# A change to a kernel

A Trainium2 kernel in raw Bass. Each change is traced through the code before it is run; then its result is given, and at the end why.

## The inputs

From the reference program:

~~~python
D_MODEL = 1024
BATCH = 1
SEQ = 256
DEPTH = 2
HEAD_DIM = 64
ROPE_DIM = HEAD_DIM // 4
ROPE_THETA = 500000.0
NORM_EPS = 1e-6
NEG = -1e30
BAND_BLOCK = 128
MAX_POS_OFFSET = 4096
NSA_HEADS = D_MODEL // HEAD_DIM
NSA_KV_HEADS = 4
NSA_GROUP = NSA_HEADS // NSA_KV_HEADS
CMP_BLOCK = 32
CMP_STRIDE = 16
CMP_HIDDEN = 4 * HEAD_DIM
SEL_BLOCK = 64
SEL_TOPN = 8
FORCE_SCORE = 1e4
WIN = 512
NSA_Q_CHUNK = 64
NSA_IN = NSA_HEADS * HEAD_DIM + 6 * NSA_KV_HEADS * HEAD_DIM + 3 * NSA_HEADS
DIL_PATTERNS = ((128, 1), (512, 4), (2048, 16))
N_DIL = len(DIL_PATTERNS)
DIL_HEADS = D_MODEL // HEAD_DIM
DIL_IN = N_DIL * 3 * DIL_HEADS * HEAD_DIM
D_FF = ((8 * D_MODEL + 3 * 256 - 1) // (3 * 256)) * 256
N_NSA_LAYERS = (DEPTH + 1) // 2
N_DIL_LAYERS = DEPTH // 2
kernel_name = 'hybrid_nsa_dilated_swiglu_trunk'
_drawn_inputs = setup_inputs
def setup_inputs(seed: int = 0) -> dict:
    key = jax.random.key(seed)
    ks = jax.random.split(key, 20)
    f32 = jnp.float32
    def nrm(k, shape, fan_in):
        return jax.random.normal(k, shape, f32) * (fan_in ** -0.5)
    def gain(k, shape):
        return 1.0 + 0.02 * jax.random.normal(k, shape, f32)
    nA, nB = N_NSA_LAYERS, N_DIL_LAYERS
    x = jax.random.normal(ks[0], (BATCH, SEQ, D_MODEL), f32)
    positions = (jax.random.randint(ks[1], (BATCH, 1), 0, MAX_POS_OFFSET, jnp.int32)
                 + jnp.arange(SEQ, dtype=jnp.int32)[None, :])
    return {
        'x': x,
        'positions': positions,
        'norm_mix_pre': gain(ks[2], (DEPTH, D_MODEL)),
        'norm_mix_post': gain(ks[3], (DEPTH, D_MODEL)),
        'norm_ffn_pre': gain(ks[4], (DEPTH, D_MODEL)),
        'norm_ffn_post': gain(ks[5], (DEPTH, D_MODEL)),
        'ffn_w_gu': nrm(ks[6], (DEPTH, D_MODEL, 2 * D_FF), D_MODEL),
        'ffn_w_down': nrm(ks[7], (DEPTH, D_FF, D_MODEL), D_FF),
        'nsa_w_in': nrm(ks[8], (nA, D_MODEL, NSA_IN), D_MODEL),
        'nsa_cmp_pos': 0.1 * jax.random.normal(ks[9], (nA, CMP_BLOCK, HEAD_DIM), f32),
        'nsa_cmp_wk1': nrm(ks[10], (nA, CMP_BLOCK * HEAD_DIM, CMP_HIDDEN), CMP_BLOCK * HEAD_DIM),
        'nsa_cmp_wk2': nrm(ks[11], (nA, CMP_HIDDEN, HEAD_DIM), CMP_HIDDEN),
        'nsa_cmp_wv1': nrm(ks[12], (nA, CMP_BLOCK * HEAD_DIM, CMP_HIDDEN), CMP_BLOCK * HEAD_DIM),
        'nsa_cmp_wv2': nrm(ks[13], (nA, CMP_HIDDEN, HEAD_DIM), CMP_HIDDEN),
        'nsa_w_o': nrm(ks[14], (nA, NSA_HEADS * HEAD_DIM, D_MODEL), NSA_HEADS * HEAD_DIM),
        'dil_w_in': nrm(ks[15], (nB, D_MODEL, DIL_IN), D_MODEL),
        'dil_w_o': nrm(ks[16], (nB, DIL_HEADS * HEAD_DIM, D_MODEL), DIL_HEADS * HEAD_DIM),
    }
def setup_inputs(seed=0):
    import zlib
    import numpy as np
    out = dict(_drawn_inputs(seed))
    spreads = {}
    factors = {'norm_ffn_post': 3.511}
    for name, (base, spread) in spreads.items():
        noise = np.random.default_rng([zlib.crc32(name.encode()), seed]).standard_normal(out[name].shape)
        drawn = base * np.exp(spread * noise) if base else spread * noise
        out[name] = __import__('jax').numpy.asarray(drawn.astype(out[name].dtype))
    for name, factor in factors.items():
        out[name] = (out[name] * factor).astype(out[name].dtype)
    return out
~~~

## The kernel

This version passes the check below. Parts that the changes do not touch are left out, as marked.

~~~python
from contextlib import ExitStack
import numpy as np
import concourse.bass as bass
from concourse import mybir
ALU = mybir.AluOpType
ACT = mybir.ActivationFunctionType
AX = mybir.AxisListType.X
F32 = mybir.dt.float32
F32R = mybir.dt.float32r
BF16 = mybir.dt.bfloat16
I32 = mybir.dt.int32
P = 128
D = 1024
S = 256
MT = S // P
KT = D // P
DH = 64
H = D // DH
HK = 4
G = H // HK
FF = 2816
FJ = FF // 256
EPS = 1e-6
NEG = -1e30
SCALE = DH ** -0.5
ROT = DH // 4
THETA = 500000.0
CMP, STRIDE = 32, 16
NC = (S - CMP) // STRIDE + 1
PIECE = 2048
RAW = 2
RING = 6
U_NSA = MT * H
AHEAD = 3
# ... lines 35 to 40 stand in the diff
N_DIL = N_FFN0 + FFN_PIECES
N_DILO = N_DIL + 36
N_FFN1 = N_DILO + 4
N_END = N_FFN1 + FFN_PIECES
class Piece:
    def __init__(self, n0, it=0):
        self.n0, self.it = n0, it
    def __add__(self, k):
        return Piece(self.n0 + k, self.it)
    @property
    def slot(self):
        return self.n0 % RING
    @property
    def raw(self):
        return self.n0 % RAW
    def loaded(self):
        return self.it * (16 * RING // RAW) + 16 * (self.n0 // RAW + 1)
    @property
    def woven(self):
        for first in (N_FFN0, N_FFN1):
            k = self.n0 - first
            if 0 <= k < FFN_PIECES - 1:
                return k < 2 or (k - 2) % 3 < 2
# ... lines 64 to 71 left out
def build(nc, x, positions, norm_mix_pre, norm_mix_post, norm_ffn_pre, norm_ffn_post, ffn_w_gu,
# ... lines 73 to 75 left out
    with ctx:
        place = [(int(nc.sbuf_base) + 31) // 32 * 32]
        def sb(name, shape, dt=F32, at=None):
            size = int(np.prod(shape[1:])) * mybir.dt.size(dt)
            if at is None:
                at = place[0]
                place[0] = (at + size + 31) // 32 * 32
            assert at + size <= nc.sbuf_usable_end, name
            return nc.alloc_sbuf_tensor_at(name, shape, dt, offset=at)
# ... lines 85 to 91 left out
        h = sb("h", [P, MT, D])
        at_tmp = zone(MT * D * 4)
        tmp = sb("tmp", [P, MT, D], at=at_tmp)
# ... lines 95 to 98 left out
        at_gp = zone(D * 4)
        g_post = sb("g_post", [P, D], at=at_gp)
# ... lines 101 to 123 left out
        hs = sb("hs", [P, MT, 256], at=at_a + 2048)
        k_z = sb("k_z", [P, 2, 2, HK, S], at=at_a + 16384)
        at_s = zone(10240)
        p_t = sb("p_t", [P, 4, 512], at=at_s)
        st_hi = sb("st_hi", [P, 512], F32R, at=at_s)
        st_lo = sb("st_lo", [P, 512], F32R, at=at_s + 2048)
        stage_rot = sb("stage_rot", [P, MT, 512], at=at_s)
        stage_dil = sb("stage_dil", [P, MT, 512], at=at_s)
        at_m = zone(2048)
        mask_dil = sb("mask_dil", [P, MT, 512], BF16, at=at_m)
        hid_v = sb("hid_v", [P, 2 * HK, G, 16], at=at_m)
        p_cmp = sb("p_cmp", [P, MT, H, 16], at=at_m)
        mask_nsa = sb("mask_nsa", [P, 2 * P], BF16)
        ident = sb("ident", [P, P])
        mask_c = sb("mask_c", [P, MT, 16])
        valid_c = sb("valid_c", [P, MT, 16])
        bd_mask = sb("bd_mask", [64, G])
        cos2 = sb("cos2", [P, MT, ROT])
        sin2 = sb("sin2", [P, MT, ROT])
        g_t = sb("g_t", [P, 48])
        inv_f = sb("inv_f", [P, ROT // 2])
        kc_bd = sb("kc_bd", [P, HK, 32])
        gates = sb("gates", [P, MT, 48])
# ... lines 147 to 153 stand in the diff
        rl = sb("rl", [P, 4, 2])
        mx_c = sb("mx_c", [P, MT, H])
        l_c = sb("l_c", [P, MT, H])
        pos_i = sb("pos_i", [P, MT], I32, at=at_a + 8192)
        pos_f = sb("pos_f", [P, MT], at=at_a + 8256)
        ang = sb("ang", [P, MT, 8], at=at_a + 8320)
        turns = sb("turns", [P, MT, 8], at=at_a + 8448)
        half_pi = sb("half_pi", [P, MT, 8], at=at_a + 8576)
        rope_a = sb("rope_a", [P, 8, ROT], at=at_s + 8192)
        rope_b = sb("rope_b", [P, 8, ROT], at=at_s + 8704)
        ps = ctx.enter_context(nc.psum_tensor("ps", [P, 8, 512], F32))
        def bank(b, off=0, n=512):
            return ps[:, b, off:off + n]
        def xt_bank(b, m, half):
            return {0: 4 + 2 * m + half, 2: 4 + m + 2 * half}.get(b, 6 + half)
        def xt_views(b, m, half, kt, dst):
            b_xt = xt_bank(b, m, half)
            return bank(b_xt, P * (kt % 4), P), dst[:, kt, m * P:(m + 1) * P]
        def unit_nsa(u):
            return u // 4 * 2 + u % 2, u // 2 % 2
        def ffn_order(j, m):
            return 2 * m + j if isinstance(j, int) and j < 2 else j * 2 + m
        def gu_bank(j, m):
# ... lines 177 to 181 left out
        def proj_bank(c, m, first):
            return (6, 5)[m] if first and c == 1 else m
        def pair_units(hg, t):
            return 16 * hg + 2 * t, 16 * hg + 2 * t + 1
        def ot_bank(hg, jq):
            return 5 + jq if hg == 0 else 7 - 2 * jq
        def ot_views(hg, jq, dst):
            return (view(ps, ot_bank(hg, jq) * 512, [[S, 2], [P, 2], [1, P]]),
                    view(dst, (4 * hg + 2 * jq) * S, [[S, 2], [1, 2], [2, P]]))
        def sem(name):
            return ctx.enter_context(nc.semaphore(name))
        raw_loaded = [[sem(f"raw_loaded{i}_{k}") for k in range(2)] for i in range(RAW)]
        hi_ready, lo_ready, piece_used = sem("hi_ready"), sem("lo_ready"), sem("piece_used")
        x_loaded = [sem(f"x_loaded{m}") for m in range(MT)]
        rows_loaded, pos_loaded, w2_loaded = sem("rows_loaded"), sem("pos_loaded"), sem("w2_loaded")
        gw_loaded, out_stored = sem("gw_loaded"), sem("out_stored")
        gp_loaded = [sem(f"gp_loaded{i}") for i in range(4)]
        ident_ready, masks_ready = sem("ident_ready"), sem("masks_ready")
        dilmask_ready, rope_ready = sem("dilmask_ready"), sem("rope_ready")
        angles_ready = sem("angles_ready")
        pool_step, dve_step = sem("pool_step"), sem("dve_step")
        rows_t, gt_ready = sem("rows_t"), sem("gt_ready")
        gw_hi_ready, gw_ready = sem("gw_hi_ready"), sem("gw_ready")
# ... lines 205 to 211 stand in the diff
        xt_psum = [sem(f"xt_psum{b}") for b in range(4)]
        xt_hi_ready = [sem(f"xt_hi_ready{b}") for b in range(4)]
        xt_ready = [sem(f"xt_ready{b}") for b in range(4)]
        proj_done = [sem(f"proj_done{i}") for i in range(2)]
        proj_out = [sem(f"proj_out{i}") for i in range(2)]
        roped = [sem(f"roped{i}") for i in range(2)]
        turned = [sem(f"turned{i}") for i in range(2)]
        turn_out = [sem(f"turn_out{i}") for i in range(2)]
        rope_parts = sem("rope_parts")
        pair_act, pair_dve = sem("pair_act"), sem("pair_dve")
        tb_f_ready, tb_hi_ready, tb_ready = sem("tb_f_ready"), sem("tb_hi_ready"), sem("tb_ready")
        gate_zero, gate_sum, gate_copied = sem("gate_zero"), sem("gate_sum"), sem("gate_copied")
        gate_turned, gate_exp = sem("gate_turned"), sem("gate_exp")
        hid_sum, hid_exp, hid_ready = sem("hid_sum"), sem("hid_exp"), sem("hid_ready")
        kc_sum, kc_out, vc_out = sem("kc_sum"), sem("kc_out"), sem("vc_out")
        hid_psum, hid_out = sem("hid_psum"), sem("hid_out")
        sc_sum, sc_ready, pc_exp, pc_ready = sem("sc_sum"), sem("sc_ready"), sem("pc_exp"), sem("pc_ready")
        pct_psum, pct_out = sem("pct_psum"), sem("pct_out")
        scores = [sem(f"scores{i}") for i in range(2)]
        masked = [sem(f"masked{i}") for i in range(2)]
        expd = [sem(f"expd{i}") for i in range(2)]
        normed = [sem(f"normed{i}") for i in range(2)]
        pt_psum = [sem(f"pt_psum{i}") for i in range(2)]
# ... lines 235 to 246 left out
        def _(sp):
            def load(pc, *parts):
                for k, (src, c, dims) in enumerate(parts):
                    if pc.n0 >= RAW and not (pc.woven and k):
                        sp.wait_ge(lo_ready, pc.halves(2 if pc.woven else k + 1) - 2 * RAW)
                    sp.dma_start(view(w_raw, pc.raw * PIECE + c, dims), src)\
# ... lines 253 to 260 left out
            def x_load(m):
                sp.dma_start(h[:, m, :], x[0, m * P:(m + 1) * P, :]).then_inc(x_loaded[m], 16)
# ... lines 263 to 265 left out
            sp.dma_start(gw_raw[:, :, 0:48], nsa_w_in[0].rearrange("(k p) c -> p k c", p=P)[:, :, 2560:2608])\
              .then_inc(gw_loaded, 16)
            sp.dma_start(pos_i[:, :], bass.AP(positions.tensor, 0, [[1, P], [P, 2]]),
                         allow_slow_non_contiguous=True).then_inc(pos_loaded, 16)
            chunk(Piece(N_SEL), w_in, 1536)
            for dst, w in ((w2k[:, :, 0, :], nsa_cmp_wk2), (w2k[:, :, 1, :], nsa_cmp_wk2), (w2v[:, :, :], nsa_cmp_wv2)):
                sp.dma_start(dst, w[0].rearrange("(k p) d -> p k d", p=P)).then_inc(w2_loaded, 16)
# ... lines 273 to 285 left out
            def ffn_loads(n0, layer):
# ... lines 287 to 289 left out
                    for half in range(2):
                        load(pc + half, *[(gu[:, 4 * half:4 * half + 4, s, bass.ds(j * 256, 256)], 256 * s,
                                           [[512, 4], [1, 256]]) for s in range(2)])
                def dn_load(pc, j):
                    load(pc, *[(dn[:, bass.ds(j * 2 + k, 1), :], D * k, [[D, 1], [1, D]]) for k in range(2)])
                def step(pc, j):
                    gu_load(pc, j)
                    dn_load(pc + 2, j - 1)
                gu_load(Piece(n0), 0)
                step(Piece(n0 + 2), 1)
                with sp.Fori(0, (FJ - 3) // 2) as it:
                    for s in range(2):
                        step(Piece(n0 + 5 + 3 * s, it), it * 2 + (2 + s))
                step(Piece(n0 + 3 * FJ - 4), FJ - 1)
                dn_load(Piece(n0 + FFN_PIECES - 1), FJ - 1)
            out_proj(N_NSAO, nsa_w_o)
            ffn_loads(N_FFN0, 0)
            for hg in range(2):
                with sp.Fori(0, 3) as pat:
                    for t in range(3):
                        chunk(Piece(N_DIL + 18 * hg + 2 * t, pat), dil_w_in[0],
                              pat * (3 * D) + (t * D + hg * 512))
            out_proj(N_DILO, dil_w_o)
# ... lines 313 to 319 stand in the diff
        @block.gpsimd
        def _(pool):
            done = [0]
            def link(ins):
                done[0] += 1
                ins.then_inc(pool_step, 1)
                pool.wait_ge(pool_step, done[0])
            link(pool.memset(ident[:, :], 0.0))
            pool.affine_select(out=ident[:, :], in_=ident[:, :], compare_op=ALU.not_equal, fill=1.0,
                               base=0, pattern=[[-1, P]], channel_multiplier=1).then_inc(ident_ready, 1)
            pool.memset(gw_raw[:, :, 48:P], 0.0).then_inc(gate_zero, 1)
            for i in range(ROT // 2):
                f = float(np.float32(THETA) ** np.float32(-2.0 * i / ROT))
                ins = pool.memset(inv_f[:, i:i + 1], f)
            ins.then_inc(rope_ready, 1)
            link(pool.memset(mask_nsa[:, :], 0.0))
            pool.affine_select(out=mask_nsa[:, P:2 * P], in_=mask_nsa[:, P:2 * P], compare_op=ALU.is_ge,
                               fill=-NEG, base=0, pattern=[[-1, P]], channel_multiplier=1)\
                .then_inc(masks_ready, 1)
            for t, good, bad in ((mask_c, 0.0, NEG), (valid_c, 1.0, 0.0)):
                link(pool.memset(t[:, :, :], good))
                pool.affine_select(out=t[:, :, :], in_=t[:, :, :], compare_op=ALU.is_ge, fill=bad,
                                   base=-(CMP - 1), pattern=[[P, MT], [-STRIDE, 16]],
# ... lines 343 to 348 left out
                                    base=0, pattern=[[-16, G]], channel_multiplier=1))
            pool.affine_select(out=bd_mask[:, :], in_=bd_mask[:, :], compare_op=ALU.is_ge, fill=0.0,
                               base=15, pattern=[[16, G]], channel_multiplier=-1).then_inc(masks_ready, 1)
            def post_gain(b, w, layer):
                pool.dma_start(g_post[:, :], bass.AP(w.tensor, layer * D, [[0, P], [1, D]]))\
                    .then_inc(gp_loaded[b - 1], 16)
            pool.wait_ge(kc_sum, 1)
            post_gain(1, norm_mix_post, 0)
            pool.wait_ge(pct_psum, 2)
            link(pool.memset(mask_dil[:, :, 0:256], 0.0))
            link(pool.memset(mask_dil[:, :, 256:512], -NEG))
            for m in range(MT):
                p0 = mask_dil[:, m, 0:256].rearrange("p (b q) -> p b q", b=2)
                link(pool.affine_select(out=p0, in_=p0, compare_op=ALU.is_ge, fill=-NEG,
                                        base=m, pattern=[[-1, 2], [-2, P]], channel_multiplier=2))
                link(pool.affine_select(out=p0, in_=p0, compare_op=ALU.is_ge, fill=-NEG,
                                        base=128 - m, pattern=[[1, 2], [2, P]], channel_multiplier=-2))
            for c, step in ((256, 2), (384, 8)):
                pd = mask_dil[:, 0, c:c + P]
                for d in range(0, P, step):
                    link(pool.affine_select(out=pd, in_=pd, compare_op=ALU.not_equal, fill=0.0,
                                            base=-d, pattern=[[-1, P]], channel_multiplier=1))
            link(pool.tensor_copy(mask_dil[:, 1, 256:512], mask_dil[:, 0, 256:512]))
# ... lines 372 to 382 stand in the diff
            def split(n, halves=(0, 1)):
                if isinstance(n, int):
                    n = Piece(n)
                if n.n0 >= N_END:
                    return
                for k in halves:
                    act.wait_ge(raw_loaded[n.raw][k], n.loaded())
                    if k == 0:
                        if n.woven:
                            act.wait_ge(raw_loaded[n.raw][1], n.loaded())
                        if n.n0 >= RING or not isinstance(n.it, int):
                            act.wait_ge(piece_used, n.used() - RING)
                    c = 1024 * k
                    act.activation(w_hi[:, n.slot, c:c + 1024], w_raw[:, n.raw, c:c + 1024], ACT.Copy)\
                       .then_inc(hi_ready, 1)
            def xt_out(b, m, half, gain):
                act.wait_ge(xt_psum[b], 2 * m + half + 1)
                for k in range(4):
                    kt = 4 * half + k
                    src, dst = xt_views(b, m, half, kt, xt_hi)
                    ins = act.activation(dst, src, ACT.Copy, scale=g_t[:, 8 * gain + kt:8 * gain + kt + 1])
                ins.then_inc(xt_hi_ready[b], 1)
            def h_squares(b, m):
                act.activation(tmp[:, m, :], h[:, m, :], ACT.Square, accum_out=ssq[:, m:m + 1])\
# ... lines 407 to 429 left out
            def proj_evac(dsts):
# ... lines 431 to 435 left out
                for dst, src in dsts(m):
                    ins = act.activation(dst, src, ACT.Copy, scale=rs[:, m:m + 1])
# ... lines 438 to 443 left out
            def turn_evac(parts):
                act.wait_ge(turned[0], tv[0] + 1)
                for dst, src, *scale in parts:
                    ins = act.activation(dst, src, ACT.Copy, scale=scale[0] if scale else 1.0)
# ... lines 448 to 453 left out
            def quads(b):
                return bank(b).rearrange("p (a t) -> p a t", a=4)
# ... lines 456 to 478 left out
            kv_sel = lambda m: [twice(stage_nsa, m, 0), (v_nsa[:, 0, m, :], bank(m, 256, 256))]
            kv_win = lambda m: [twice(stage_nsa, m, 0), (v_nsa[:, 1, m, :], bank(m, 256, 256))]
# ... lines 481 to 484 left out
            for m in range(MT):
                ins = act.activation(gates[:, m, :], bank(3, 256 + 48 * m, 48), ACT.Copy,
# ... lines 487 to 505 left out
            for kv, b in enumerate((3, 6)):
                act.wait_ge(hid_sum, kv + 1)
                r = slice(64 * kv, 64 * kv + 64)
# ... lines 509 to 511 left out
            q_rows = lambda m: [(stage_nsa[:, m, :], bank(m)), (stage_rot[:, m, :], bank(m))]
# ... lines 513 to 549 left out
            def ot_evac(hk):
                act.wait_ge(pv_done[0], hk + 1)
                act.activation(xt_hi[:, 2 * hk:2 * hk + 2, :],
                               bank(5 + hk % 2).rearrange("p (a t) -> p a t", a=2), ACT.Copy)\
                   .then_inc(ot_hi[0], 1)
            def pt_evac(i, w, n):
                act.wait_ge(pt_psum[i], w + 1)
                act.activation(p_t[:, w % 4, 0:n], bank(3 + w % 2, 0, n), ACT.Copy).then_inc(pt_out[i], 1)
# ... lines 558 to 577 left out
            def post_squares(b, m):
                act.wait_ge(acc_done[b], m + 1)
                act.activation(tmp[:, m, :], ps[:, 2 * m:2 * m + 2, :].rearrange("p a c -> p (a c)"),
# ... lines 581 to 592 left out
            def ffn(layer, n0):
                b = 1 + 2 * layer
                def silu_step(j, m):
                    act.wait_ge(gu_done[layer], ffn_order(j, m) + 1)
                    act.activation(silu[:, m, :], bank(gu_bank(j, m), 0, 256), ACT.Silu, scale=rs[:, m:m + 1])\
                       .then_inc(silu_done[layer], 1)
                def ht_out(j, m):
                    act.wait_ge(ht_psum[layer], ffn_order(j, m) + 1)
                    act.activation(view(st_hi, m * P, [[S, 2], [1, P]]),
                                   bank(6 + m, 0, 256).rearrange("p (a t) -> p a t", a=2), ACT.Copy)\
# ... lines 603 to 655 left out
            def dil_proj(hg, pat, n, first=False):
                e0 = 18 * hg
                t0 = 12 * hg
                def evac(c, m):
                    act.wait_ge(proj_done[1], pat * 6 + (e0 + tile_order(c, m, first) + 1))
                    dst = stage_dil[:, m, :] if c < 2 else view(v_dil, pat * (MT * 512) + m * 512, [[1, 512]])
# ... lines 662 to 666 left out
                    act.activation(dst, bank(proj_bank(c, m, first)), ACT.Copy, scale=scale)\
# ... lines 668 to 713 left out
            def ot_dil(hg, jq):
                act.wait_ge(pv_done[1], 2 * hg + jq + 1)
                src, dst = ot_views(hg, jq, xt_hi)
                act.activation(dst, src, ACT.Copy).then_inc(ot_hi[1], 1)
# ... lines 718 to 729 left out
                            exp_unit(1, w, 512, 1)
                    if hg == 1 and t in (0, 2, 7):
                        ot_dil(*{0: (0, 0), 2: (0, 1), 7: (1, 0)}[t])
            ot_dil(1, 1)
            to_ffn(3, N_DILO, 3)
            ffn(1, N_FFN1)
        @block.vector
        def _(dve):
            done = [0]
            def link(ins):
                done[0] += 1
                ins.then_inc(dve_step, 1)
                dve.wait_ge(dve_step, done[0])
            def split(n, halves=(0, 1)):
                if isinstance(n, int):
                    n = Piece(n)
                if n.n0 >= N_END:
                    return
                for k in halves:
                    dve.wait_ge(hi_ready, n.halves(k + 1))
                    c = 1024 * k
                    dve.tensor_tensor(w_lo[:, n.slot, c:c + 1024], w_raw[:, n.raw, c:c + 1024],
# ... lines 752 to 769 stand in the diff
                dve.wait_ge(rs_ready[b], m + 1)
            def xt_lo_out(b, m, half, gain):
                dve.wait_ge(xt_hi_ready[b], 2 * m + half + 1)
                for k in range(4):
                    kt = 4 * half + k
                    src, dst = xt_views(b, m, half, kt, xt_lo)
                    _, hi = xt_views(b, m, half, kt, xt_hi)
                    ins = dve.scalar_tensor_tensor(dst, src, g_t[:, 8 * gain + kt:8 * gain + kt + 1],
                                                   hi.bitcast(F32), ALU.mult, ALU.subtract)
                ins.then_inc(xt_ready[b], 1)
            dve.wait_ge(rows_t, 1)
            dve.tensor_copy(g_t[:, :], bank(2, 0, 48)).then_inc(gt_ready, 1)
            xt_lo_out(0, 0, 0, 0)
            split(0)
            xt_lo_out(0, 0, 1, 0)
            split(1)
            xt_lo_out(0, 1, 0, 0)
            xt_lo_out(0, 1, 1, 0)
            for m in range(MT):
                h_rs(0, m)
            split(2)
            dve.wait_ge(gw_hi_ready, 1)
            dve.tensor_tensor(gw_lo[:, :, :], gw_raw[:, :, :], gw_hi[:, :, :].bitcast(F32), ALU.subtract)\
# ... lines 793 to 796 left out
            link(dve.tensor_tensor(ang[:, :, :], view(pos_f, 0, [[1, MT], [0, 8]]),
                                   view(inv_f, 0, [[0, MT], [1, 8]]), ALU.mult))
            link(dve.tensor_scalar(turns[:, :, :], ang[:, :, :], 1.0 / TWO_PI, MAGIC, ALU.mult, ALU.add))
            link(dve.tensor_scalar(turns[:, :, :], turns[:, :, :], MAGIC, None, ALU.subtract))
            c1 = 6.28125
            c2 = float(np.floor((TWO_PI - c1) * 2.0 ** 21) / 2.0 ** 21)
            for c in (c1, c2, TWO_PI - c1 - c2):
                link(dve.scalar_tensor_tensor(ang[:, :, :], turns[:, :, :], -c, ang[:, :, :],
                                              ALU.mult, ALU.add))
            link(dve.tensor_scalar(ang[:, :, :], ang[:, :, :], 3.1415925, -3.1415925, ALU.min, ALU.max))
            link(dve.scalar_tensor_tensor(half_pi[:, :, :], ang[:, :, :], -1.0, ang[:, :, :],
                                          ALU.mult, ALU.min))
            dve.tensor_scalar(half_pi[:, :, :], half_pi[:, :, :], TWO_PI / 4, None, ALU.add)\
               .then_inc(angles_ready, 1)
            def rope(i, e, stage, m, heads, table):
# ... lines 812 to 816 left out
                dve.tensor_tensor(a, x16, view(cos2, table * ROT, [[0, heads], [1, ROT]]), ALU.mult)
                dve.tensor_tensor(rope_b[:, 0:heads, 0:8], x2, view(sin2, table * ROT, [[0, heads], [1, 8]]),
                                  ALU.mult)
                link(dve.tensor_tensor(rope_b[:, 0:heads, 8:16], x1,
                                       view(sin2, table * ROT + 8, [[0, heads], [1, 8]]), ALU.mult))
                dve.tensor_tensor(x16, a, b, ALU.add).then_inc(roped[i], 1)
# ... lines 823 to 826 left out
            dve.tensor_scalar(sin2[:, :, 0:8], sin2[:, :, 8:16], -1.0, None, ALU.mult)
# ... lines 828 to 835 left out
            def blocks(kv):
                for k0 in (0, 8):
                    ins = dve.tensor_tensor(view(tb_f, k0 * 64, [[64, 8], [16, HK], [1, NC]]),
                                            view(pair, kv * HK * S + 2 * k0, [[2, 8], [S, HK], [STRIDE, NC]]),
                                            view(g_t, 32 + k0, [[1, 8], [0, HK], [0, NC]]), ALU.add)
# ... lines 841 to 870 left out
            link(dve.tensor_scalar(e_hid[:, :], e_hid[:, :], 1.0, None, ALU.add))
            link(dve.reciprocal(e_hid[:, :], e_hid[:, :]))
            for kv, b in enumerate((3, 6)):
                r = slice(64 * kv, 64 * kv + 64)
                ins = dve.tensor_tensor(hid_r[r, :], ps[r, b, 0:256], e_hid[r, :], ALU.mult)
# ... lines 876 to 878 left out
            link(dve.tensor_scalar(flat, flat, 1.0, None, ALU.add))
# ... lines 880 to 892 left out
            for hk in range(HK):
                ins = dve.tensor_tensor(view(vc_bd, hk * G * DH, [[DH, G], [1, DH]], n=64),
                                        view(ps, 6 * 512 + P + hk * DH, [[0, G], [1, DH]], n=64),
                                        view(bd_mask, 0, [[1, G], [0, DH]], n=64), ALU.mult)
            ins.then_inc(vc_out, 1)
            def cmp_scores(r):
                dve.wait_ge(sc_sum, r + 1)
                p, b = p_cmp[:, :, 8 * r:8 * r + 8, :], 7 if r else 3
                link(dve.tensor_tensor(p, bank(b, 0, 256).rearrange("p (m a c) -> p m a c", m=MT, a=8),
                                       view(mask_c, 0, [[16, MT], [0, 8], [1, 16]]), ALU.add))
# ... lines 903 to 907 left out
            def cmp_sums(r):
                dve.wait_ge(pc_exp, r + 1)
                p, l = p_cmp[:, :, 8 * r:8 * r + 8, :], l_c[:, :, 8 * r:8 * r + 8]
                link(dve.tensor_reduce(l, p, AX, ALU.add))
                link(dve.reciprocal(l, l))
                link(dve.tensor_tensor(l, l, gates[:, :, 8 * r:8 * r + 8], ALU.mult))
            def cmp_probs(r):
                p = p_cmp[:, :, 8 * r:8 * r + 8, :]
                link(dve.tensor_tensor(p, p, view(l_c, 8 * r, [[H, MT], [1, 8], [0, 16]]), ALU.mult))
                dve.tensor_tensor(p, p, view(valid_c, 0, [[16, MT], [0, 8], [1, 16]]), ALU.mult)\
# ... lines 918 to 922 left out
            def mask_unit(i, w, n, masks):
# ... lines 924 to 926 left out
                for br, mask in enumerate(masks):
                    ins = dve.tensor_tensor_reduce(
                        out=probs[:, w % 4, br * n:(br + 1) * n], in0=bank(score_bank(w), br * n, n),
                        in1=mask, scale=1.0, scalar=INF, op0=ALU.add, op1=ALU.min,
                        accum_out=mn[:, w % 4, br:br + 1])
                ins.then_inc(masked[i], 1)
            def norm_unit(i, w, n, gate_cols):
# ... lines 934 to 936 left out
                for br, gate in enumerate(gate_cols):
                    p = probs[:, w % 4, br * n:(br + 1) * n]
                    if gate is None:
                        ins = dve.tensor_scalar(p, p, rl[:, w % 4, br:br + 1], None, ALU.mult)
                    else:
                        ins = dve.tensor_scalar(p, p, rl[:, w % 4, br:br + 1], gate, ALU.mult, ALU.mult)
# ... lines 943 to 947 left out
            def ot_lo(hk):
                dve.wait_ge(ot_hi[0], hk + 1)
                kts = slice(2 * hk, 2 * hk + 2)
                dve.tensor_tensor(xt_lo[:, kts, :], bank(5 + hk % 2).rearrange("p (a t) -> p a t", a=2),
                                  xt_hi[:, kts, :].bitcast(F32), ALU.subtract).then_inc(ot_ready[0], 1)
            mask_unit(0, 0, P, [mask_nsa[:, P:2 * P]] * 2)
            mask_unit(0, 1, P, [mask_nsa[:, P:2 * P]] * 2)
            norm_nsa(0)
            cmp_sums(0)
            cmp_probs(0)
            rope(0, 10, stage_rot, 1, 8, 1)
            second_half = {8: cmp_scores, 9: cmp_less_max, 12: cmp_sums, 13: cmp_probs}
            for s in range(2, U_NSA + 1):
                if s < U_NSA:
                    n = P * (unit_nsa(s)[1] + 1)
                    mask_unit(0, s, n, [mask_nsa[:, 2 * P - n:2 * P]] * 2)
                norm_nsa(s - 1)
                if s in second_half:
                    second_half[s](1)
                if s >= 15 and s % 8 == 7:
                    ot_lo((s - 15) // 8)
            split(16)
            ot_lo(HK - 1)
            def add_post(b, m):
                dve.wait_ge(sq_post[b], m + 1)
                link(rsqrt(ssq[:, MT + m:MT + m + 1], rs_post[:, m:m + 1]))
                if m == 0:
# ... lines 975 to 982 stand in the diff
                split(n + 5)
                add_post(b, 0)
                split(n + 6)
                split(n + 7)
                xt_lo_out(b, 0, 0, gain)
                xt_lo_out(b, 0, 1, gain)
                add_post(b, 1)
                h_rs(b, 0)
            def ffn(layer, n0):
                def hs_step(j, m):
                    dve.wait_ge(silu_done[layer], ffn_order(j, m) + 1)
                    dve.scalar_tensor_tensor(hs[:, m, :], bank(gu_bank(j, m), 256, 256), rs[:, m:m + 1],
                                             silu[:, m, :], ALU.mult, ALU.mult).then_inc(hs_ready[layer], 1)
                def ht_out(j, m):
                    dve.wait_ge(ht_hi[layer], ffn_order(j, m) + 1)
                    hi = view(st_hi, m * P, [[S, 2], [1, P]])
                    dve.tensor_tensor(view(st_lo, m * P, [[S, 2], [1, P]]),
                                      bank(6 + m, 0, 256).rearrange("p (a t) -> p a t", a=2),
                                      hi.bitcast(F32), ALU.subtract).then_inc(ht_ready[layer], 1)
                def step(j, nx):
                    split(nx)
                    ht_out(j - 1, 1)
# ... lines 1005 to 1049 left out
            def dil_proj(hg, pat, n, first=False):
# ... lines 1051 to 1054 left out
                if first:
# ... lines 1056 to 1068 left out
                    dve.tensor_copy(rs_perm[:, :], bank(7, 0, MT)).then_inc(rs_perm_ready, 1)
# ... lines 1070 to 1082 left out
            def rope_dil(staged, products, m):
# ... lines 1084 to 1086 left out
                dve.tensor_tensor(rope_a[:, :, :], x16, view(cos2, table * ROT, [[0, 8], [1, ROT]]), ALU.mult)
                dve.tensor_tensor(rope_b[:, :, 0:8], view(stage_dil, m * 512 + 8, [[DH, 8], [1, 8]]),
                                  view(sin2, table * ROT, [[0, 8], [1, 8]]), ALU.mult)
                dve.tensor_tensor(rope_b[:, :, 8:16], view(stage_dil, m * 512, [[DH, 8], [1, 8]]),
                                  view(sin2, table * ROT + 8, [[0, 8], [1, 8]]), ALU.mult)\
                   .then_inc(rope_parts, 1)
                dve.wait_ge(rope_parts, products)
                dve.tensor_tensor(x16, rope_a[:, :, :], rope_b[:, :, :], ALU.add).then_inc(roped[1], 1)
                dve.wait_ge(roped[1], products)
            def ot_dil(hg, jq):
                dve.wait_ge(ot_hi[1], 2 * hg + jq + 1)
                src, dst = ot_views(hg, jq, xt_lo)
                _, hi = ot_views(hg, jq, xt_hi)
                dve.tensor_tensor(dst, src, hi.bitcast(F32), ALU.subtract).then_inc(ot_ready[1], 1)
# ... lines 1101 to 1121 left out
        def _(pe):
# ... lines 1123 to 1141 left out
            def gemm(b, m, pc, first, last, done=None, mid=None, need=None, by_parity=False):
                for half in range(2):
# ... lines 1144 to 1148 left out
                    for u in range(4):
# ... lines 1150 to 1152 left out
                        cols = slice(m, S, 2) if by_parity else slice(m * P, (m + 1) * P)
                        ins = three(bank(b), xt_hi[:, kt, cols], xt_lo[:, kt, cols],
                                    w_hi[:, p.slot, c:c + 512], w_lo[:, p.slot, c:c + 512],
                                    kt == 0, kt == KT - 1)
                    if half == 0:
                        if last:
                            ins.then_inc(piece_used, 1)
                    elif done is not None:
                        ins.then_inc(done, 1)
                        owed[0] = int(last)
                    elif last:
# ... lines 1164 to 1170 left out
            for m in range(MT):
# ... lines 1172 to 1174 left out
                if m == 0:
                    pe.wait_ge(rows_loaded, 48)
                    pe.transpose(bank(2, 0, 48), rows[:, :], ident[0:48, 0:48]).then_inc(rows_t, 1)
# ... lines 1178 to 1201 left out
            def compress(kv, n, b):
                pe.wait_ge(tb_ready, 2)
                for kt in range(16):
# ... lines 1205 to 1207 left out
                    ins = three(bank(b, 0, 256), tb_hi[:, kt, :, :].rearrange("p a b -> p (a b)"),
# ... lines 1209 to 1217 left out
            for kt in range(KT):
                ins = three(bank(3, 0, 256), gw_hi[:, kt, :], gw_lo[:, kt, :],
# ... lines 1220 to 1225 left out
            for m in range(MT):
                ins = pe.transpose(bank(3, 256 + 48 * m, 48), gates_t[:, m * P:(m + 1) * P], ident[0:48, 0:48])
# ... lines 1228 to 1252 left out
            for kt in range(2):
                mm(bank(6, 0, 64), w2k[:, kt, :, :].rearrange("p a d -> p (a d)"), hid_k[:, kt, :],
                   kt == 0, kt == 1)
            for hk in range(HK):
                for kt in range(2):
                    ins = mm(ps[0:64, 6, P + hk * DH:P + hk * DH + DH],
                             hid_v[:, HK * kt + hk, :, :].rearrange("p g c -> p (g c)"), w2v[:, kt, :],
# ... lines 1260 to 1264 left out
            def cmp_scores(r):
                pe.wait_ge(kc_out, 1)
                pe.wait_ge(turn_out[0], 6 + 2 * r)
                for m in range(MT):
                    for k in range(4):
                        ins = pe.matmul(bank(7 if r else 3, P * m + 32 * k, 32),
# ... lines 1271 to 1273 left out
            def cmp_turn(r):
                pe.wait_ge(pc_ready, r + 1)
                for k in range(4):
                    hk, m = 2 * r + k // 2, k % 2
                    ins = pe.transpose(ps[0:64, 6 + r, P * k:P * k + P],
                                       p_cmp[:, m, G * hk:G * hk + G, :].rearrange("p a c -> p (a c)"),
# ... lines 1280 to 1282 left out
            def scores_nsa(u):
# ... lines 1284 to 1287 left out
                pe.matmul(bank(score_bank(u), 0, 2 * n), q_t[:, hd // 2, m * P:(m + 1) * P],
# ... lines 1289 to 1299 left out
            def turn_probs(i, w, blocks):
# ... lines 1301 to 1303 left out
                for k in range(blocks):
                    ins = pe.transpose(bank(3 + w % 2, P * k, P), probs[:, w % 4, P * k:P * k + P],
# ... lines 1306 to 1313 left out
            def pv_nsa(u):
                hd, m = unit_nsa(u)
                hk, c = hd // G, hd // 2 % 2 * S + m * P
                if hk >= 2 and u % 8 == 0:
                    pe.wait_ge(ot_ready[0], hk - 1)
                pv(0, u, view(ps, (5 + hk % 2) * 512 + c, [[1, P]], p0=DH * (hd % 2), n=DH),
                   [v_nsa[:, br, kb, hk * DH:(hk + 1) * DH] for br in range(2) for kb in range(m + 1)])
                if hd % 2:
                    if u < 4:
                        pe.wait_ge(pct_out, 1)
                    elif hk == 2 and hd % G == 1:
                        pe.wait_ge(pct_out, 2)
                    g0 = hd % G // 2 * P
                    ins = pe.matmul(bank(5 + hk % 2, c, P), vc_bd[:, hk, g0:g0 + P], pc_t[:, 2 * hk + m, :],
                                    start=False, stop=True, skip_group_check=True)
                    if u % 8 == 7:
                        ins.then_inc(pv_done[0], 1)
            for s in range(2, U + 5):
                if s < U:
                    scores_nsa(s)
                if s == 2:
                    cmp_turn(0)
                if s == 3:
                    pe.wait_ge(turn_out[0], 7)
                    turn_q(7, 1, 7, 5)
                if s == 4:
                    pe.wait_ge(turn_out[0], 8)
                if s == 6:
                    cmp_scores(1)
                if s == 15:
                    cmp_turn(1)
                if 3 <= s < U + 3:
                    turn_probs(0, s - 3, 2 * (unit_nsa(s - 3)[1] + 1))
                if s >= 5:
                    pv_nsa(s - 5)
            def out_proj(b, n, ready):
                pcs = (Piece(n), Piece(n + 2))
                gemm(0, 0, pcs[0], True, False, need=lambda half: pe.wait_ge(ready, 2 * half + 2))
                gemm(1, 0, pcs[1], True, False, done=acc_done[b])
# ... lines 1353 to 1363 stand in the diff
                def gu(j, m, pc, mid=None, need=None):
                    gemm(gu_bank(j, m), m, pc, m == 0, m == 1, done=gu_done[layer], mid=mid, need=need)
                def ht_turn(j, m):
                    pe.wait_ge(hs_ready[layer], ffn_order(j, m) + 1)
                    for k in range(2):
                        ins = turn(6 + m, k, hs[:, m, P * k:P * k + P])
                    ins.then_inc(ht_psum[layer], 1)
                def down(j, m, pc, first=False, last=False):
                    pe.wait_ge(ht_ready[layer], ffn_order(j, m) + 1)
                    if m == 0:
                        pe.wait_ge(lo_ready, pc.halves(2))
                    for k in range(2):
                        for n in range(2):
                            c = k * D + 512 * n
                            cols = slice(k * S + m * P, k * S + (m + 1) * P)
                            ins = three(bank(2 * m + n), st_hi[:, cols], st_lo[:, cols],
                                        w_hi[:, pc.slot, c:c + 512], w_lo[:, pc.slot, c:c + 512],
                                        first and k == 0, last and k == 1)
                    if last:
                        ins.then_inc(acc_done[b + 1], 1)
                    elif m == 1:
                        ins.then_inc(piece_used, 1)
                def step(j, pc):
                    gu(j, 0, pc, mid=lambda: ht_turn(j - 1, 1))
                    down(j - 1, 0, pc + 2)
                    gu(j, 1, pc, mid=lambda: ht_turn(j, 0))
                    down(j - 1, 1, pc + 2)
                def need(m):
# ... lines 1392 to 1398 stand in the diff
                gu(1, 0, Piece(n0 + 2), mid=turn_h)
                pe.wait_ge(xt_ready[b], 3)
                ht_turn(0, 0)
                gu(0, 1, Piece(n0), need=need(1))
                down(0, 0, Piece(n0 + 4), first=True)
                ht_turn(1, 0)
                gu(1, 1, Piece(n0 + 2), mid=lambda: ht_turn(0, 1))
                down(0, 1, Piece(n0 + 4), first=True)
                assert owed[0] == 0
                with pe.Fori(0, (FJ - 3) // 2) as it:
                    for s in range(2):
                        step(it * 2 + (2 + s), Piece(n0 + 5 + 3 * s, it))
                j, pc, end = FJ - 1, Piece(n0 + 3 * FJ - 4), Piece(n0 + FFN_PIECES - 1)
                gu(j, 0, pc, mid=lambda: ht_turn(j - 1, 1))
                down(j - 1, 0, pc + 2)
                ht_turn(j, 0)
                down(j, 0, end, last=True)
                gu(j, 1, pc)
                down(j - 1, 1, pc + 2)
                ht_turn(j, 1)
                if layer == 0:
                    turn_h2(0, 0)
                    turn_h2(0, 1)
                down(j, 1, end, last=True)
# ... lines 1423 to 1470 left out
            def scores_pair_dil(hg, t):
# ... lines 1472 to 1475 left out
                for pat, c, k0, n in ((0, 0, 0, S), (1, 256, m * P, P), (2, 384, m * P, P)):
                    for odd, w in enumerate(ws):
                        j = t // 2 * 2 + odd
                        ins = pe.matmul(bank(score_bank(w), c, n), qk(pat, 0, j, m * P, P),
# ... lines 1480 to 1518 left out
def kernel(**inputs):
# ... lines 1520 to 1528 left out
    out = nc.dram_tensor("out_h", (1, S, D), F32, kind="ExternalOutput").ap()
# ... lines 1530 to 1532 left out
~~~

## The check

Each version is built for the chip and then run in the instruction-level simulator with its race detector on. The run must end, and the outputs must be finite and agree with the reference within bounds. A version can fail by a data race, a semaphore race, a deadlock, NaN or inf, wrong values, a read of memory that it has not written, or a refusal by the build. The simulator fills memory that was never written with NaN and refuses most reads of bytes that still belong to an earlier tile.

## Change 1, to the kernel above

~~~diff
--- before.py
+++ after.py
@@ -35,6 +35,7 @@
 TWO_PI = 6.283185307179586
 MAGIC = 12582912.0
 INF = 3.0e38
+RS_MAGIC, RS_A, RS_K = float(0x5F210000), 1.207094421068867, 1.3861413103946667
 N_CMPKV, N_SEL, N_WIN, N_WK1, N_WV1, N_Q, N_NSAO = 0, 2, 4, 6, 8, 10, 14
 N_FFN0 = 18
 FFN_PIECES = 3 * FJ
@@ -147,7 +148,7 @@
         rs = sb("rs", [P, MT])
         rs_post = sb("rs_post", [P, MT])
         ssq = sb("ssq", [P, 2 * MT])
-        nt = sb("nt", [P, 4])
+        nt = sb("nt", [P, 6])
         rs_perm = sb("rs_perm", [P, MT])
         mn = sb("mn", [P, 4, 2])
         l_u = sb("l_u", [P, 4, 2])
@@ -205,7 +206,7 @@
         acc_done = [sem(f"acc_done{b}") for b in range(5)]
         sq_post = [sem(f"sq_post{b}") for b in range(5)]
         post_ready = [sem(f"post_ready{b}") for b in range(5)]
-        h_ready = [sem(f"h_ready{b}") for b in range(5)]
+        h_ready = [[sem(f"h_ready{b}_{half}") for half in range(2)] for b in range(5)]
         sq_h = [sem(f"sq_h{b}") for b in range(4)]
         rs_ready = [sem(f"rs_ready{b}") for b in range(4)]
         rs_turned, rs_perm_ready = sem("rs_turned"), sem("rs_perm_ready")
@@ -313,7 +314,7 @@
             ffn_loads(N_FFN1, 1)
             for q in range(2 * MT):
                 m, half = q // 2, q % 2
-                sp.wait_ge(h_ready[4], q + 1)
+                sp.wait_ge(h_ready[4][half], m + 1)
                 sp.dma_start(out[0, m * P:(m + 1) * P, half * 512:(half + 1) * 512],
                              h[:, m, half * 512:(half + 1) * 512]).then_inc(out_stored, 16)
             sp.wait_ge(out_stored, 16 * 2 * MT)
@@ -372,11 +373,12 @@
             pool.sem_inc(dilmask_ready, 1)
             nexts = {1: (norm_ffn_post, 0), 2: (norm_mix_post, 1), 3: (norm_ffn_post, 1)}
             for b in range(1, 5):
-                for q in range(2 * MT):
-                    m, c = q // 2, slice(512 * (q % 2), 512 * (q % 2) + 512)
-                    pool.wait_ge(post_ready[b], q + 1)
-                    pool.tensor_tensor(h[:, m, c], h[:, m, c], tmp[:, m, c], ALU.add).then_inc(h_ready[b], 1)
+                for m in range(MT):
+                    pool.wait_ge(post_ready[b], m + 1)
+                    pool.tensor_tensor(h[:, m, 0:512], h[:, m, 0:512], tmp[:, m, 0:512], ALU.add)\
+                        .then_inc(h_ready[b][0], 1)
                 if b < 4:
+                    pool.wait_ge(h_ready[b][1], MT)
                     post_gain(b + 1, *nexts[b])
         @block.scalar
         def _(act):
@@ -752,18 +754,17 @@
                                       w_hi[:, n.slot, c:c + 1024].bitcast(F32), ALU.subtract)\
                        .then_inc(lo_ready, 1)
             def rsqrt(total, dst):
-                v, hv, y, t = (nt[:, i:i + 1] for i in range(4))
+                v, hv, hk, y, t, y15 = (nt[:, i:i + 1] for i in range(6))
+                link(dve.tensor_scalar(v, total, 1.0 / D, EPS, ALU.mult, ALU.add))
                 dve.tensor_scalar(hv, total, -0.5 / D, -0.5 * EPS, ALU.mult, ALU.add)
-                link(dve.tensor_scalar(v, total, 1.0 / D, EPS, ALU.mult, ALU.add))
-                link(dve.tensor_scalar(y.bitcast(I32), v.bitcast(I32), 1, None, ALU.logical_shift_right))
-                link(dve.tensor_scalar(y.bitcast(I32), y.bitcast(I32), -1.0, float(0x5F3759DF),
-                                       ALU.mult, ALU.add))
-                for i in range(3):
-                    link(dve.scalar_tensor_tensor(t, y, hv, y, ALU.mult, ALU.mult))
-                    last = dve.scalar_tensor_tensor(y if i < 2 else dst, t, 1.5, y, ALU.add, ALU.mult)
-                    if i < 2:
-                        link(last)
-                return last
+                link(dve.tensor_scalar(y.bitcast(I32), v.bitcast(I32), -0.5, RS_MAGIC, ALU.mult, ALU.add))
+                link(dve.scalar_tensor_tensor(t, y, hv, y, ALU.mult, ALU.mult))
+                dve.tensor_scalar(hk, hv, RS_K * RS_K, None, ALU.mult)
+                link(dve.scalar_tensor_tensor(y, t, RS_A, y, ALU.add, ALU.mult))
+                dve.tensor_scalar(y15, y, 1.5 * RS_K, None, ALU.mult)
+                link(dve.scalar_tensor_tensor(t, y, hk, y, ALU.mult, ALU.mult))
+                link(dve.scalar_tensor_tensor(t, t, 5.0 / 3.0, t, ALU.add, ALU.mult))
+                return dve.scalar_tensor_tensor(dst, t, 1.25, y15, ALU.add, ALU.mult)
             def h_rs(b, m):
                 dve.wait_ge(sq_h[b], m + 1)
                 rsqrt(ssq[:, m:m + 1], rs[:, m:m + 1]).then_inc(rs_ready[b], 1)
@@ -975,8 +976,13 @@
                     dve.wait_ge(gp_loaded[b - 1], 16)
                 for half in range(2):
                     c = slice(512 * half, 512 * half + 512)
-                    dve.scalar_tensor_tensor(tmp[:, m, c], bank(2 * m + half), rs_post[:, m:m + 1],
-                                             g_post[:, c], ALU.mult, ALU.mult).then_inc(post_ready[b], 1)
+                    ins = dve.scalar_tensor_tensor(tmp[:, m, c], bank(2 * m + half), rs_post[:, m:m + 1],
+                                                   g_post[:, c], ALU.mult, ALU.mult)
+                    if half == 0:
+                        ins.then_inc(post_ready[b], 1)
+                link(ins)
+                dve.tensor_tensor(h[:, m, 512:D], h[:, m, 512:D], tmp[:, m, 512:D], ALU.add)\
+                   .then_inc(h_ready[b][1], 1)
             def to_ffn(b, n, gain):
                 split(n + 3)
                 split(n + 4)
@@ -1353,11 +1359,11 @@
                 gemm(2, 1, pcs[0], False, True)
                 def turn_m0():
                     for half in range(2):
-                        pe.wait_ge(h_ready[b], half + 1)
+                        pe.wait_ge(h_ready[b][half], 1)
                         xt_turn(b, 0, half, h)
                 gemm(3, 1, pcs[1], False, True, done=acc_done[b], mid=turn_m0)
             def turn_h2(m, half):
-                pe.wait_ge(h_ready[2], 2 * m + half + 1)
+                pe.wait_ge(h_ready[2][half], m + 1)
                 xt_turn(2, m, half, h)
             def ffn(layer, n0):
                 b = 1 + 2 * layer
@@ -1392,7 +1398,7 @@
                     return lambda half: pe.wait_ge(xt_ready[b], 2 * m + half + 1)
                 def turn_h():
                     for half in range(2):
-                        pe.wait_ge(h_ready[b], 3 + half)
+                        pe.wait_ge(h_ready[b][half], 2)
                         pe.wait_ge(xt_ready[b], 1 + half)
                         xt_turn(b, 1, half, h)
                 gu(0, 0, Piece(n0), need=need(0))
~~~

### Trace

1. Hunks in order.
 - Constants: adds `RS_MAGIC, RS_A, RS_K`.
 - `nt` grows from `[P, 4]` to `[P, 6]`.
 - `h_ready` becomes five pairs, one semaphore per column half.
 - SP output loop waits `h_ready[4][half]` at `m + 1`.
 - Pool adds only columns 0:512 of `h`, and waits `h_ready[b][1] >= MT` before the next `post_gain`.
 - `rsqrt` is rewritten with columns `v, hv, hk, y, t, y15`.
 - `add_post` increments `post_ready` only for half 0, links half 1, then adds `h[:, m, 512:D]` on the Vector engine.
 - PE `turn_m0`, `turn_h2` and `turn_h` wait on the pairs.

2. Space and names. `nt` was 4*4 = 16 bytes and is now 24. `place[0] = (at + size + 31) // 32 * 32` takes 32 bytes either way, so no later address moves. Five semaphores are added. The printed declarations come to roughly 120 before the change, against the 256 on the core, of which some are reserved; the omitted declaration lines are few. No sign of a refusal there.

3. Is the magic step legal and exact enough? `tensor_scalar(y.bitcast(I32), v.bitcast(I32), -0.5, RS_MAGIC, ALU.mult, ALU.add)` is integer in, integer out, with fp32 immediates, the form the removed `-1.0, float(0x5F3759DF)` line had. The Trainium skill says Vector arithmetic converts integers to fp32, exact only below 2^24. The bits of v near 2^30 are therefore rounded to a spacing of 64 or 128, which halves to an integer. 0x5F210000 has sixteen zero low bits and is exact as fp32. The relative error in y is about 1e-5, only a perturbed starting guess.

4. Do the constants converge?
 - v = 1: bits 0x3F800000, half 0x1FC00000, y = 0x3F610000 = 0.878906. t = -0.5*0.772476 = -0.386238; t + A = 0.820856; times y = 0.721456; times K = 1.00004.
 - v = 2: y = 0x3F210000 = 0.628906; t = -0.395523; 0.811571*0.628906 = 0.510402; times K = 0.70749 against 0.707107, off by 5.4e-4.
 - v = 1.5: y = 0.753906; t = -0.426281; 0.780813*0.753906 = 0.588660; times K = 0.815965 against 0.816497, off by -6.5e-4.
 - v = 3: y = 0.503906; t = -0.380883; product 0.416334; times K = 0.577097 against 0.577350, off by -4.4e-4.

 The pattern repeats for every factor 4 of v.

5. The last stage. With u = v(Ky)^2, `t = y*hk*y` is -u/2. Then `(t + 5/3)*t` is u²/4 - 5u/6; adding 1.25 and multiplying by `y15 = 1.5*K*y` gives Ky(15 - 10u + 3u²)/8. That is the third-order correction for the inverse root. With |u - 1| near 1.3e-3 the remainder is about 5/16 of its cube, under 1e-9. Values agree to fp32 rounding.

6. Hazards inside `rsqrt`. The skill warns that a consecutive same-engine read after write can be stale unless a semaphore wait or an intervening op separates them. v is linked before its reader. hv is unlinked, but the y op follows it and is linked before t reads hv; the Vector queue is strict FIFO. hk is followed by the linked y; y15 by two linked t ops before dst. For overwrites: the first t is read by the linked y op before being rewritten, and hv's last reader hk precedes a link. A second call starts with linked v, then rewrites hv after hk has long finished; t and y15, read by the previous dst, are rewritten several links later. Every dependent pair has a link between.

7. Does `dst` reach its consumers? `h_rs` puts `rs_ready[b]` on the returned instruction, and `add_post` wraps the call in `link`. Both take the single last instruction, so the handoff survives.

8. `add_post`, by hand for b = 1, m = 0. Half 0 writes `tmp[:, 0, 0:512]`, post_ready 1. Half 1 writes 512:1024, and `link(ins)` waits for it. The new add then reads that tmp and `h[:, 0, 512:D]`, both operands in SBUF fp32, and increments `h_ready[1][0+1]` to 1. Pool waits post_ready >= 1 and adds columns 0:512. The two engines touch disjoint columns. For m = 1 the values are 2 and 2. Each half semaphore has a single engine incrementing it, so no wait can be met by a different producer.

9. Is the old `h` ordered before the new Vector access? For b = 1 the data came by the x load; the first `h_rs(0, m)` waited `sq_h[0]`, posted by the Scalar square that read h. For later b, earlier Vector additions are covered by the `link` waits that follow them, and `sq_post[b]` descends from `acc_done[b]`, hence from PE work that consumed the earlier transposes. Transposes and squares of the previous h therefore precede the overwrite.

10. `tmp` reuse by the Scalar engine. `h_squares` writes all of `tmp[:, m, :]` and reads all of h. Its callers are omitted, but no Scalar line naming `h_ready` is in the diff. What prints is `xt_out` waiting `xt_psum[b]`, which follows PE waits on both halves. A half-1 wait by PE now implies that the Vector add, and so its tmp read, is finished; half 0 implies Pool's. The exact call order in `to_ffn` cannot be confirmed.

11. `g_post` overwrite. Previously Pool had waited all four `post_ready` values. Now after the loop `post_ready` is 2 and `pool.wait_ge(h_ready[b][1], MT)` requires the second add, issued after the linked m = 1 half-1 read of `g_post`. All four reads are done before the DMA. `gp_loaded[b]` still gates the next use.

12. PSUM banks 0..3. PE's `turn_m0` waits 1 on both halves, `turn_h` waits 2 on both, `turn_h2` waits m + 1. Old thresholds 1, 2, 3, 4 map to [0]>=1, [1]>=1, [0]>=2, [1]>=2. The half-1 bank read precedes its linked add, so the wait still frees the bank.

13. Deadlock? Maximum counts are h_ready 2 and 2, post_ready 2; printed waits ask at most 2. The Vector engine gains only a self-link, and Pool's new wait depends on `add_post(b,1)`, which needs nothing from Pool later than its m = 0 add, ahead of that wait. SP's last round asks [4][0]>=2 and [4][1]>=2, both reached. A hidden wait on post_ready 3 or 4 would stall, but no printed line has one.

14. Weighing. No fault is found. The riskiest new access is the Vector add into `h[:, m, 512:D]` with its early Pool release of `g_post`; `link(ins)` and `pool.wait_ge(h_ready[b][1], MT)` close it. The residual risk is an omitted consumer of `post_ready` or the Scalar order around `tmp`. The version is expected to pass.

Verdict before the run: it passes the check (chance of passing: 89 in 100).

### Result

The version passed the check. It also gave the right result on a Trainium2 chip.

## Why change 1 passed

A near version failed with a data race:

~~~text
RaceCondition: Single-core race (core 0)
WRITE(g_post_58) without proper synchronization with prior op READ(g_post_58) which is DVE instruction #427, but this WRITE is only synchronized with DVE instructions through #426. The current op is SDMA packets on SWDGE queue 0 (qPoolDynamic) engines 0,1,2,3,4,5,6,7,8,9,10,11,12,13,14,15 (#1 on engine 0).
[cut]
~~~

From that version to this one:

~~~diff
--- before.py
+++ after.py
@@ -379,4 +379,5 @@
                         .then_inc(h_ready[b][0], 1)
                 if b < 4:
+                    pool.wait_ge(h_ready[b][1], MT)
                     post_gain(b + 1, *nexts[b])
         @block.scalar
~~~

The easiest place to break was `g_post`, which Pool overwrites by `post_gain(b + 1, *nexts[b])`. The Vector engine reads it in two halves per `m`, but `post_ready[b]` is now raised only under `if half == 0:`. After Pool's loop it is 2, which vouches for the Vector stream through the m = 1, half-0 read, one instruction short of the last `g_post` read.

`pool.wait_ge(h_ready[b][1], MT)` closes that gap. The second `h_ready[b][1]` increment sits on the add into `h[:, m, 512:D]` for m = 1, issued after `link(ins)` has waited for the half-1 read to finish.

The near version differs by that one line. Its message has the `g_post` write by the Pool DMA queue ordered through DVE #426 only, with the read at #427. Likely #426 is the m = 1 half-0 read and #427 the half-1 read; the message does not say which `b`.

The deciding rule comes from the code and the message: a wait on a compute instruction's increment orders a DMA behind that instruction and its engine's earlier compute, not behind that engine's later reads. Elsewhere, `link` separates the dependent pairs of the new `rsqrt`, and its constants converge to fp32 rounding.

The trace in hindsight. The forecast was right. Step 11 decided it: it found that `post_ready` stops at 2 and that the wait on `h_ready[b][1]` covers the m = 1 half-1 read, which fits the one-instruction gap in the near version's message. Recounted: the seeds 0x3F610000, 0x3F210000, 0x3F410000 and 0x3F010000, the errors 5.4e-4, -6.5e-4 and -4.4e-4, the 15 - 10u + 3u² factor, and `nt` at 16 then 24 bytes in a 32-byte slot.

Step 2's total, step 9's order, step 10's `tmp` reuse and step 13's hidden waits rested partly on left-out lines. The pass settles steps 2, 10 and 13 for this build and simulator run; the chip gave the right result too.

To carry over. When a change drops a semaphore increment from the last of several reads of a buffer, check each DMA that refills that buffer: its remaining wait must be met only by an instruction at or after the last read's completion, not by an earlier read's increment.
